# A change to a kernel

A Trainium2 kernel in Tile. Each change is traced through the code before it is run; then its result is given, and at the end why.

## The inputs

From the reference program:

~~~python
D_MODEL = 1024
BATCH = 1
SEQ = 512
DEPTH = 2
DN_HEADS = 8
DN_HEAD_DIM = 128
DN_WIDTH = DN_HEADS * DN_HEAD_DIM
DN_CONV = 4
DN_CHUNK = 64
DA_HEADS = 12
DA_HEAD_DIM = 64
DA_WIDTH = DA_HEADS * DA_HEAD_DIM
DA_PATTERNS = ((128, 1), (512, 4), (2048, 16))
DA_BLOCK = 128
ALIBI_MAX_EXP = 8.0
D_FF = 2816
MACARON_WEIGHT = 0.5
NORM_EPS = 1e-6
N_ADA = 9
IN_SPLITS = (3 * DN_WIDTH, DN_WIDTH, DN_HEADS, DN_HEADS,
             DA_WIDTH, DA_WIDTH, DA_WIDTH, D_MODEL, D_MODEL)
IN_COLS = 3 * DN_WIDTH + DN_WIDTH + 2 * DN_HEADS + 3 * DA_WIDTH + 2 * D_MODEL
kernel_name = "hybrid_deltanet_dilated_attn_macaron_adaln"
_drawn_inputs = setup_inputs
def setup_inputs(seed: int = 0) -> dict:
    key = jax.random.key(seed)
    ks = jax.random.split(key, 24)
    f32 = jnp.float32
    D = D_MODEL
    def nrm(k, shape, scale):
        return jax.random.normal(k, shape, f32) * scale
    x = nrm(ks[0], (BATCH, SEQ, D), 1.0)
    c = nrm(ks[1], (BATCH, D), 1.0)
    ada_w = nrm(ks[2], (DEPTH, D, N_ADA * D), 0.5 * D ** -0.5)
    ada_b = nrm(ks[3], (DEPTH, N_ADA * D), 0.02)
    ln_ffn1 = 1.0 + nrm(ks[4], (DEPTH, D), 0.02)
    ln_mix = 1.0 + nrm(ks[5], (DEPTH, D), 0.02)
    ln_ffn2 = 1.0 + nrm(ks[6], (DEPTH, D), 0.02)
    ffn1_wg = nrm(ks[7], (DEPTH, D, D_FF), D ** -0.5)
    ffn1_wu = nrm(ks[8], (DEPTH, D, D_FF), D ** -0.5)
    ffn1_wd = nrm(ks[9], (DEPTH, D_FF, D), D_FF ** -0.5)
    w_in = nrm(ks[10], (DEPTH, D, IN_COLS), D ** -0.5)
    conv_w = nrm(ks[11], (DEPTH, DN_CONV, 3 * DN_WIDTH), DN_CONV ** -0.5)
    a_log = jnp.log(jax.random.uniform(ks[12], (DEPTH, DN_HEADS), f32, 1.0, 16.0))
    dt = jnp.exp(jax.random.uniform(ks[13], (DEPTH, DN_HEADS), f32,
                                    math.log(1e-3), math.log(1e-1)))
    dt_bias = dt + jnp.log(-jnp.expm1(-dt))
    dn_norm = 1.0 + nrm(ks[14], (DEPTH, DN_HEAD_DIM), 0.02)
    w_a = nrm(ks[15], (DEPTH, DN_WIDTH, D), DN_WIDTH ** -0.5)
    w_b = nrm(ks[16], (DEPTH, DA_WIDTH, D), DA_WIDTH ** -0.5)
    w_o = nrm(ks[17], (DEPTH, D, D), D ** -0.5)
    ffn2_wg = nrm(ks[18], (DEPTH, D, D_FF), D ** -0.5)
    ffn2_wu = nrm(ks[19], (DEPTH, D, D_FF), D ** -0.5)
    ffn2_wd = nrm(ks[20], (DEPTH, D_FF, D), D_FF ** -0.5)
    final_norm = 1.0 + nrm(ks[21], (D,), 0.02)
    return {"x": x, "c": c, "ada_w": ada_w, "ada_b": ada_b,
            "ln_ffn1": ln_ffn1, "ln_mix": ln_mix, "ln_ffn2": ln_ffn2,
            "ffn1_wg": ffn1_wg, "ffn1_wu": ffn1_wu, "ffn1_wd": ffn1_wd,
            "w_in": w_in, "conv_w": conv_w, "a_log": a_log, "dt_bias": dt_bias,
            "dn_norm": dn_norm, "w_a": w_a, "w_b": w_b, "w_o": w_o,
            "ffn2_wg": ffn2_wg, "ffn2_wu": ffn2_wu, "ffn2_wd": ffn2_wd,
            "final_norm": final_norm}
def setup_inputs(seed=0):
    import zlib
    import numpy as np
    out = dict(_drawn_inputs(seed))
    spreads = {}
    factors = {'ln_ffn1': 8.0, 'ln_mix': 8.0, 'ln_ffn2': 8.0, 'dn_norm': 8.0, 'final_norm': 2.75}
    for name, (base, spread) in spreads.items():
        noise = np.random.default_rng([zlib.crc32(name.encode()), seed]).standard_normal(out[name].shape)
        drawn = base * np.exp(spread * noise) if base else spread * noise
        out[name] = __import__('jax').numpy.asarray(drawn.astype(out[name].dtype))
    for name, factor in factors.items():
        out[name] = (out[name] * factor).astype(out[name].dtype)
    return out
~~~

## The kernel

This version passes the check below. Parts that the changes do not touch are left out, as marked.

~~~python
import math
from contextlib import ExitStack
import concourse.bass as bass
import concourse.tile as tile
from concourse import mybir
from concourse._compat import with_exitstack
F32 = mybir.dt.float32
F32R = mybir.dt.float32r
I32 = mybir.dt.int32
AF = mybir.ActivationFunctionType
OP = mybir.AluOpType
AX = mybir.AxisListType
PSUM = bass.MemoryType.PSUM
DRAM = bass.MemoryType.DRAM
L = 2
D = 1024
S = 512
NF = 8
FF = 22
NT = 4
DH = 8
EPS = 1e-6
JOIN = (2, 1, 1, 1, 1, 1, 1, 0)
TAIL = 4
LAT, MARGIN = 150, 200
SUMS, SPREAD = 24, 54
NBIG = 84
AHEAD = 1.75
CHUNKS = ((0, 6), (6, 12), (12, 16), (16, 22))
T_BA = -1
T_DA = 32
T_GA = 50
T_GB = 58
MIX = ([("head", i) for i in range(4)] + [("pair", 0), ("pair", 1), ("head", 4), ("pair", 2), ("head", 5),
                                          ("pair", 3), ("head", 6), ("pair", 4), ("head", 7), ("pair", 5)])
def ffn_order(first):
    seq = [("gu", i) for i in range(first)]
    nxt = first
    for ci, (lo, hi) in enumerate(CHUNKS):
        while nxt < min(hi + 1, FF):
            seq.append(("pair", nxt))
            nxt += 2
        seq.append(("down", ci))
    return seq
def first_gu(l, f):
    return 6 if (l, f) == (0, 0) else 4
@with_exitstack
def trunk(ctx: ExitStack, tc: tile.TileContext, x, c, ada_w, ada_b, ln, w_gu, w_dn, w_in, w_ba, conv_w,
# ... lines 49 to 51 left out
    const = ctx.enter_context(tc.tile_pool(name="const", bufs=1))
    wp = ctx.enter_context(tc.tile_pool(name="wp", bufs=1))
    bigp = ctx.enter_context(tc.tile_pool(name="bigp", bufs=NBIG))
    dnp = ctx.enter_context(tc.tile_pool(name="dnp", bufs=1))
    sp = ctx.enter_context(tc.tile_pool(name="sp", bufs=2))
    psp = ctx.enter_context(tc.tile_pool(name="psp", bufs=8, space=PSUM))
    drp = ctx.enter_context(tc.tile_pool(name="drp", bufs=2, space=DRAM))
    uid = [0]
    def nm(s):
        uid[0] += 1
        return f"{s}_{uid[0]}"
    def big(s, shape=(128, 512), dt=F32):
        return bigp.tile(list(shape), dt, name=nm(s), tag="big")
    def bank(s, shape=(128, 512)):
        return psp.tile(list(shape), F32, name=nm(s), tag="ps")
    def small(s, shape, dt=F32, bufs=2):
        return sp.tile(list(shape), dt, name=nm(s), tag=s, bufs=bufs)
    clock, ready = {"S": 0.0, "D": 0.0}, {}
    est = {"mark": 0.0}
    PRICE = {"V": (66, 1.042), "A": (93, 0.83), "P": (150, 2.1)}
    class Engine:
        def __init__(self, key, engine):
            self.key, self.engine = key, engine
            clock[key] = 0.0
# ... lines 76 to 99 left out
    V, A, P, T = (Engine(k_, e_) for k_, e_ in zip("VAPT", (nc.vector, nc.scalar, nc.gpsimd, nc.tensor)))
    def load(out, in_):
        clock["S"] = max(clock["S"], clock["T"], ready.get(in_.tensor.name, 0.0) + LAT) + 475
        clock["D"] = max(clock["D"], clock["S"] + 650) + 4 * math.prod(out.shape) / 360
        ready[out.tensor.name] = clock["D"] + 500
        est["mark"] = max(est["mark"], clock["D"] + 500)
        nc.sync.dma_start(out=out, in_=in_)
    cm = const.tile([128, 4, 128], F32, name="cm")
    triu, after, ident, onesm = (cm[:, i, :] for i in range(4))
    caT = [None, None]
    h = [big("h") for k in range(NF)]
    sel = const.tile([128, 16], F32, name="sel")
    after_r = const.tile([128, 128], F32R, name="after_r")
    lnt = const.tile([128, 3 * L, NF], F32, name="lnt")
    fin = const.tile([128, NF], F32, name="fin")
    adab = const.tile([128, L, 72], F32, name="adab")
    mod = const.tile([128, L, 72], F32, name="mod")
    acc2 = const.tile([128, L, 72, 2], F32, name="acc2")
    cw = const.tile([128, L, 24, 4], F32, name="cw")
    dnn = const.tile([128, L], F32, name="dnn")
    alog = const.tile([128, L, DH], F32, name="alog")
    dtb = const.tile([128, L, DH], F32, name="dtb")
# ... lines 122 to 124 left out
    def c_load():
        for i in range(2):
            caT[i] = big("ca")
            nc.sync.dma_start(out=caT[i], in_=bass.AP(tensor=c.tensor, offset=c.offset + 512 * i,
                                                      ap=[[0, 128], [1, 512]]))
    def c_silu():
        for i in range(2):
            t = big("ct")
            A.activation(out=t, in_=caT[i], func=AF.Tanh, scale=0.5)
            V.scalar_tensor_tensor(out=caT[i], in0=t, scalar=1.0, in1=caT[i], op0=OP.add, op1=OP.mult)
# ... lines 135 to 156 left out
    def run(lane, gen):
        lanes[lane].append([gen, 0.0])
    def tick():
        for n in lanes:
            step(n)
        ada_tick()
    def drain(*names):
        while any(lanes[n] for n in names):
            t = clock["T"]
            for n in lanes:
                step(n)
            if clock["T"] == t:
                clock["T"] += 100
# ... lines 170 to 208 left out
    st = {"load": 0, "split": 0, "use": 0, "ahead": 3, "lead": 0, "raw": 4}
    raws, splits, sums, pend = {}, {}, {}, []
    ADD_AGE = 3
    def w_load():
# ... lines 213 to 218 left out
        if narrow:
            raws[n] = wp.tile([128, nk, 32], F32, name=nm("wb"), tag="wb", bufs=1)
# ... lines 221 to 239 left out
    def w_add(age=0):
        while pend and pend[0][0] >= age:
            _, out, src = pend.pop(0)
            nc.gpsimd.dma_start(out=out, in_=src, accum_op=OP.add)
        for p in pend:
            p[0] += 1
    def weight(job):
        return 4 if job[1] is None else 1
    def halves(r):
        wh, wl = big("wh", (128, r.shape[1], 128), F32R), big("wl", (128, r.shape[1], 128), F32R)
        A.activation(out=wh, in_=r, func=AF.Copy)
        V.tensor_tensor(out=wl, in0=r, in1=wh.bitcast(F32), op=OP.subtract)
        return wh, wl
    def w_sums(n):
        while st["load"] <= n + 1:
            w_load()
        w_add()
        (a11, a12), (s1, a22) = (raws[i] for i in (n, n + 1))
        s2, s4 = (big(f"ws{i}", (128, 4, 128)) for i in (2, 4))
        P.tensor_tensor(out=s2, in0=s1, in1=a11, op=OP.add)
        P.tensor_tensor(out=s4, in0=a12, in1=s2, op=OP.add)
        sums[n] = [s1, s2, *sums[n], s4]
# ... lines 262 to 268 left out
        for n_, j_ in jobs[st["split"]:st["split"] + 4]:
# ... lines 270 to 292 left out
    def w_fill():
        while len(raws) < st["raw"] and st["load"] < len(units):
            w_load()
    def w_ahead(lead):
        while st["split"] < len(jobs) and st["lead"] < lead:
            w_split()
    def w_get(key, ahead=None, part=None):
        job = jobs[st["use"]]
        ahead = st["ahead"] if ahead is None else ahead
        assert units[job[0]][0] == key and job[1] == part, (units[job[0]][0], key, job, part)
        while st["split"] <= st["use"]:
            if ahead < 0:
                break
            w_split()
        st["use"] += 1
        st["lead"] -= weight(job)
        w_ahead(4 * ahead)
        return splits.pop(job)
    Q = 3
    def mm_list(lst, q=Q):
        for i, (ps, lhsT, rhs, start, stop) in enumerate(lst):
            T.matmul(ps, lhsT=lhsT, rhs=rhs, start=start, stop=stop, skip_group_check=q != Q)
            if i % q == q - 1:
                tick()
    def passes(w, xs, ks, sl=slice(0, S)):
        return ([(w[k][0], xs[k][0][:, sl]) for k in ks] + [(w[k][1], xs[k][0][:, sl]) for k in ks]
                + [(w[k][0], xs[k][1][:, sl]) for k in ks])
    def dense(key, xs):
        w = w_get(key)
        ps = bank("mm")
        lst = passes(w, xs, range(len(xs)))
        mm_list([(ps, a, b, i == 0, i == len(lst) - 1) for i, (a, b) in enumerate(lst)])
        return ps
    def dense_pair(keys, us, ts):
        X, Y, Z = bank("mX"), bank("mY"), bank("mZ")
# ... lines 328 to 330 left out
        def b(k0, sl):
            return [(us[k][0][:, sl], us[k][1][:, sl]) for k in range(k0, k0 + 4)]
        def copy(out, ps):
            A.activation(out=out, in_=ps[:, lo], func=AF.Copy)
        def add(out, ps):
            V.tensor_tensor(out=out, in0=ps[:, lo], in1=out, op=OP.add)
        def copy_add(out, ps):
            copy(c3, ps)
            V.tensor_tensor(out=out, in0=c3, in1=out, op=OP.add)
# ... lines 340 to 349 left out
        return c1, c2
    def dense_late(keys, xs):
        ws = [w_get(k_) for k_ in keys]
        pss = [bank("mm") for _ in keys]
        n = len(xs) - 1
        for w, ps in zip(ws, pss):
            lst = passes(w, xs, range(n))
            mm_list([(ps, a, b, i == 0, False) for i, (a, b) in enumerate(lst)])
        for w, ps in zip(ws, pss):
            lst = passes(w, xs, [n])
            mm_list([(ps, a, b, False, i == 2) for i, (a, b) in enumerate(lst)])
        return pss
# ... lines 362 to 374 left out
    NADA = 4
    def ada_load():
        n = ada["load"]
        if n < len(ada_seq):
            l, col, i = ada_seq[n]
            r = big("ad")
            load(out=r, in_=ada_w[l, col][:, 512 * i:512 * i + 512])
            ada_raw[n] = r
            ada["load"] += 1
    def ada_step(split=False):
        n = ada["pos"]
        while ada["load"] < min(n + (NADA if ada["rate"] > 0 else 1), ada["stop"]):
# ... lines 387 to 397 left out
    def ada_tick():
        if ada["rate"] <= 0 or ada["pos"] >= ada["stop"]:
            return
        ada["cnt"] += ada["rate"]
        while ada["cnt"] >= 1 and ada["pos"] < ada["stop"]:
            ada["cnt"] -= 1
            ada_step()
    def ada_need(l, g):
        sl = slice(8 * g, 8 * g + 8)
        last = max(i for i, (l_, c_, _) in enumerate(ada_seq) if l_ == l and sl.start <= c_ < sl.stop)
        while ada["pos"] <= last:
            ada_step()
        m = mod[:, l, sl]
        V.tensor_tensor(out=m, in0=acc2[:, l, sl, 0], in1=acc2[:, l, sl, 1], op=OP.add)
        V.tensor_tensor(out=m, in0=m, in1=adab[:, l, sl], op=OP.add)
        return m
# ... lines 414 to 424 left out
        for _ in range(iters):
# ... lines 426 to 437 left out
    def rsqrt_small(E, v, n, s):
        for y in rsqrt_ops(E, v, n, s):
            pass
        return y
    nacc = {}
    HALF = [slice(0, 256), slice(256, 512)]
    def norm_sq(k, sl=slice(0, S)):
        if k == 0:
            nacc["t"] = big("acc")
        sq = nacc["t"] if k == 0 else big("sq")
        A.activation(out=sq[:, sl], in_=h[k][:, sl], func=AF.Square)
        def add():
            if k:
                V.tensor_tensor(out=nacc["t"][:, sl], in0=nacc["t"][:, sl], in1=sq[:, sl], op=OP.add)
        return add
    def norm_acc(k, adds):
        adds.append(norm_sq(k))
        if len(adds) > 1:
            adds.pop(0)()
    class Norm:
        def __init__(self, t0, n):
            self.t0, self.n, self.acc = t0, n, nacc["t"]
        def sums(self):
            self.ps = bank("ns")
            self.b = self.ps[:, :128 * self.n] if self.n < NT else bank("nb")
            c0 = 128 * self.n if self.n < NT else 0
            for i in range(self.n):
                t = self.t0 + i
                T.matmul(self.ps[:, c0 + i:c0 + i + 1], lhsT=self.acc[:, 128 * t:128 * t + 128],
                         rhs=onesm[:, 0:1], start=True, stop=True)
            self.src = self.ps[:, c0:c0 + self.n]
        def newton(self):
            v = small("nv", [128, self.n])
            V.tensor_scalar(out=v, in0=self.src, scalar1=1.0 / D, scalar2=EPS, op0=OP.mult, op1=OP.add)
            yield
            it = rsqrt_ops(V, v, self.n, "nr")
            for y in it:
                self.r = y
                yield
        def spread(self):
            for i in range(self.n):
                T.matmul(self.b[:, 128 * i:128 * i + 128], lhsT=self.r[:, i:i + 1].to_broadcast([128, 128]),
                         rhs=ident, start=True, stop=True)
    def gains(l, i):
        sh, sc = ada_need(l, 3 * i), ada_need(l, 3 * i + 1)
        G = small("G", [128, NF], bufs=4)
        V.scalar_tensor_tensor(out=G, in0=sc, scalar=1.0, in1=lnt[:, 3 * l + i, :], op0=OP.add, op1=OP.mult)
        return G, sh
    def u_ops(k, u, sl, b, G, sh, y=None):
        n = sl.stop - sl.start
        y1, y = big("y1"), big("y")[:, :n] if y is None else y[:, sl]
        V.tensor_tensor(out=y1[:, :n], in0=h[k][:, sl], in1=b, op=OP.mult)
        A.activation(out=u[0][:, sl], in_=y1[:, :n], func=AF.Identity, scale=G, bias=sh)
        P.tensor_scalar(out=y, in0=y1[:, :n], scalar1=G, scalar2=sh, op0=OP.mult, op1=OP.add)
        def low():
            V.tensor_tensor(out=u[1][:, sl], in0=y, in1=u[0][:, sl].bitcast(F32), op=OP.subtract)
        return y, low
    def halves_sums(ys):
        lo, hi = HALF
        h12 = dnp.tile([128, 4, 2, 256], F32R, name=nm("th"), tag="MT")
        l12 = dnp.tile([128, 4, 2, 256], F32R, name=nm("tl"), tag="W")
        h34 = [dnp.tile([128, 2, 2, 256], F32R, name=nm("th"), tag=t_) for t_ in ("bt", "R")]
        ts = [[None] * 4 for _ in range(4)]
        l34 = [None] * 4
        def make(k0):
            for k in range(k0, 4, 2):
# ... lines 504 to 507 left out
                E = (P, V)[k0]
# ... lines 509 to 524 left out
    def pull(gen, n=1):
        for _ in range(n):
            next(gen, None)
    def tail(keys, xs, gt, nxt, Gs, adds):
        o0 = NF - len(keys)
        ws = [w_get(k_, ahead=len(keys) - 1 - i) for i, k_ in enumerate(keys)]
# ... lines 531 to 533 left out
        def mms(j, hf):
            lst = passes(ws[j], xs, range(nk), HALF[hf])
            return [(pss[j][:, HALF[hf]], a, b, i == 0, i == len(lst) - 1) for i, (a, b) in enumerate(lst)]
        def upd(j, hf):
            o, sl = o0 + j, HALF[hf]
            V.scalar_tensor_tensor(out=h[o][:, sl], in0=pss[j][:, sl], scalar=gt[:, o:o + 1], in1=h[o][:, sl],
                                   op0=OP.mult, op1=OP.add)
            return norm_sq(o, sl)
# ... lines 542 to 551 left out
        def to(pos):
            nonlocal at
            mm_list(rest[at:pos])
            at = pos
# ... lines 556 to 566 left out
        def scaled(E, k, hf):
            z = zs[4 * hf + k // 2][:, k % 2, :]
            if E is A:
                A.activation(out=z, in_=h[k][:, HALF[hf]], func=AF.Copy, scale=fin[:, k:k + 1])
            else:
                E.tensor_scalar(out=z, in0=h[k][:, HALF[hf]], scalar1=fin[:, k:k + 1], scalar2=None, op0=OP.mult)
        def result(k, b, hf):
            z = zs[4 * hf + k // 2]
            V.tensor_tensor(out=z, in0=z, in1=b[:, None, :].to_broadcast([128, 2, 256]), op=OP.mult)
            nc.sync.dma_start(out=out[k:k + 2, :, HALF[hf]].rearrange("k p s -> p k s"), in_=z)
# ... lines 577 to 604 left out
        us = [(big("uh", dt=F32R), big("ul", dt=F32R)) for _ in range(NF)]
        narrow = [k_[0] == "in" and k_[2] == T_BA for k_ in nxt[2]]
        ys = {}
        yt = [big("y") for _ in range(NF)] if not any(narrow) else [None] * NF
        def first(k, hf):
            for w, p, thin in zip(nws, pn, narrow):
                if thin:
                    for j in range(k - 3, k + 1) if k % 4 == 3 else ():
                        c = slice(32 * (j % 4), 32 * (j % 4) + 32)
                        T.matmul(p[c, HALF[hf]], lhsT=w[:, j, :], rhs=ys.pop(j),
                                 start=j < 4, stop=j >= 4)
                else:
                    for part in range(2):
                        T.matmul(p[:, HALF[hf]], lhsT=w[k][part], rhs=us[k][0][:, HALF[hf]],
                                 start=k == 0 and part == 0, stop=False)
        def late(hf):
            return [(p[:, HALF[hf]], w[k][0], us[k][1][:, HALF[hf]], False, k == NF - 1)
                    for w, p, thin in zip(nws, pn, narrow) if not thin for k in range(NF)]
        def uo(k, hf):
            ys[k], low = u_ops(k, us[k], HALF[hf], (n0, n1)[hf].b, G[:, k:k + 1], sh[:, k:k + 1], yt[k])
            return low
        g1 = n1.newton()
        low = None
        for k in range(NF):
            nlow = uo(k, 0)
            if k == 1:
                adds.append(upd(TAIL - 1, 1))
                adds.pop(0)()
            if k == 2:
                adds.pop(0)()
            if k >= 4:
                pull(g1)
# ... lines 637 to 663 left out
    def start(l, keys):
# ... lines 665 to 667 left out
        def loads(k):
            if k < NF:
                ada_load()
                ada_load()
                for _ in range(JOIN[k]):
                    w_load()
                ada_load()
                ada_load()
# ... lines 676 to 693 left out
        def y1():
            if len(y1s) < NF:
                t = big("y1")
                V.tensor_tensor(out=t, in0=h[len(y1s)], in1=nm_.b, op=OP.mult)
                y1s.append(t)
        def mm(j, q, part, x):
            T.matmul(pss[j], lhsT=ws[j][q][part], rhs=us[q][x], start=q == part == x == 0,
                     stop=q == NF - 1 and x == 1)
        def joining(k):
            for _ in range(JOIN[k]):
                w_split(load=False)
                ws.append(w_get(keys[len(ws)], ahead=-1))
        def scales(k):
            for _ in range(2):
                ada_step(split=True)
        scales(0)
        for k in range(NF):
# ... lines 711 to 750 left out
            for j in range(now):
                mm(j, k, 0, 1)
        A.activation(out=after_r, in_=after, func=AF.Copy)
        V.tensor_tensor(out=sel, in0=ident[:, 0:16], in1=ident[:, 32:48], op=OP.add)
        for g in (64, 96):
# ... lines 756 to 759 left out
    def split(y, s):
        hi, lo = big(s + "h", dt=F32R), big(s + "l", dt=F32R)
        A.activation(out=hi, in_=y, func=AF.Copy)
        V.tensor_tensor(out=lo, in0=y, in1=hi.bitcast(F32), op=OP.subtract)
        return hi, lo
    def ffn(l, f, us, pss, ts, nxt):
        act = {}
        st.update(ahead=AHEAD, raw=4)
        ada.update(rate=0.13, stop=min(len(ada_seq), 144 * l + 96 * f + 80))
        if (l, f) != (0, 0):
            ada["rate"] = 0.0
            c_load()
            def late():
                for _ in range(24):
                    yield False
                c_silu()
                ada["rate"] = 0.13
            run("post", late())
        seq = ffn_order(first_gu(l, f))
        def gate(cs, done):
            for c_, sign in zip(cs, (0.5, -0.5)):
                t = big("t")
                A.activation(out=t, in_=c_, func=AF.Tanh, scale=sign)
                yield
                V.scalar_tensor_tensor(out=c_, in0=t, scalar=1.0, in1=c_, op0=OP.add, op1=OP.mult)
                done.append(c_)
                yield
        def product(i, gs, done, ups):
            for j, (c_, y) in enumerate(zip(gs, ups)):
                while len(done) <= j:
                    yield False
                V.tensor_tensor(out=y, in0=c_, in1=y, op=OP.mult)
                yield
                act[i + j] = split(y, "a")
                yield
# ... lines 795 to 797 left out
        for (pg, _), t in zip(there, tanhs):
            A.activation(out=t, in_=pg, func=AF.Tanh, scale=0.5)
        for (pg, pu), t, y in zip(there, tanhs, ys):
            V.scalar_tensor_tensor(out=t, in0=t, scalar=1.0, in1=pg, op0=OP.add, op1=OP.mult)
            V.tensor_tensor(out=y, in0=t, in1=pu, op=OP.mult)
        for i, y in enumerate(ys):
            act[i] = split(y, "a")
        for kind, i in seq[len(there):]:
# ... lines 806 to 822 left out
            else:
# ... lines 824 to 828 left out
                lo, hi = CHUNKS[i]
                xs = [act.pop(j) for j in range(lo, hi)]
                last = i == len(CHUNKS) - 1
                st["ahead"] = 4 if last else AHEAD
                if last:
                    ada["rate"] = 0.0
# ... lines 835 to 837 left out
                while o < (NF - TAIL if last else NF):
                    if last and o:
                        st["ahead"] = 3 + o
                    if last and o == 0:
                        pd = dense_late([("dn", l, f, i, q) for q in range(3)], xs)
                    else:
                        pd = [dense(("dn", l, f, i, o), xs)]
                    for p in pd:
                        V.scalar_tensor_tensor(out=h[o], in0=p, scalar=gt[:, o:o + 1], in1=h[o],
# ... lines 847 to 849 left out
                        o += 1
        return tail([("dn", l, f, i, q) for q in range(NF - TAIL, NF)], xs, gt, nxt, Gs, adds)
    def mixer(l, us, pss, _, nxt):
        hd = {}
        sc = {}
        def g_chain(pba):
            ba = big("ba")
            A.activation(out=ba, in_=pba, func=AF.Copy)
            yield
            pt = bank("bat", [128, NT, 16])
            for t in range(NT):
                T.matmul(pt[:, t, :], lhsT=ba[:, 128 * t:128 * t + 128], rhs=sel, start=True, stop=True)
            yield
            eb = small("eb", [128, NT, DH])
            A.activation(out=eb, in_=pt[:, :, :DH], func=AF.Exp, scale=-1.0)
            xa = small("xa", [128, NT, DH])
            V.tensor_tensor(out=xa, in0=pt[:, :, DH:], in1=dtb[:, l:l + 1, :].to_broadcast([128, NT, DH]),
                            op=OP.add)
            na = small("na", [128, NT, DH])
            V.scalar_tensor_tensor(out=na, in0=xa, scalar=-1.0, in1=xa, op0=OP.mult, op1=OP.min)
            V.tensor_scalar(out=xa, in0=xa, scalar1=0.0, scalar2=None, op0=OP.max)
            ea = small("ea", [128, DH])
            A.activation(out=ea, in_=alog[:, l, :], func=AF.Exp)
            en = small("en", [128, NT, DH])
            A.activation(out=en, in_=na, func=AF.Exp)
            P.tensor_scalar(out=eb, in0=eb, scalar1=1.0, scalar2=None, op0=OP.add)
            P.tensor_scalar(out=ea, in0=ea, scalar1=-1.0, scalar2=None, op0=OP.mult)
            yield
            beta = small("beta", [128, NT, DH])
            V.reciprocal(out=beta, in_=eb)
            dn_ = small("dn_", [128, NT, DH])
            P.tensor_scalar(out=dn_, in0=en, scalar1=2.0, scalar2=None, op0=OP.add)
            yield
            V.reciprocal(out=dn_, in_=dn_)
            P.tensor_tensor(out=en, in0=en, in1=dn_, op=OP.mult)
            P.tensor_tensor(out=dn_, in0=en, in1=en, op=OP.mult)
            p = small("pl", [128, NT, DH])
            P.tensor_scalar(out=p, in0=dn_, scalar1=2.0 / 15, scalar2=2.0 / 13, op0=OP.mult, op1=OP.add)
            for n in (11, 9, 7, 5, 3, 1):
                P.tensor_tensor(out=p, in0=p, in1=dn_, op=OP.mult)
                P.tensor_scalar(out=p, in0=p, scalar1=2.0 / n, scalar2=None, op0=OP.add)
            P.tensor_tensor(out=p, in0=p, in1=en, op=OP.mult)
            P.tensor_tensor(out=p, in0=p, in1=xa, op=OP.add)
            g = small("g", [128, NT, DH])
            P.tensor_tensor(out=g, in0=p, in1=ea[:, None, :].to_broadcast([128, NT, DH]), op=OP.mult)
            yield
            pg = bank("gs", [128, 3, NT, DH])
            for i, m in enumerate((triu, after, onesm)):
                T.matmul(pg[:, i], lhsT=m, rhs=g, start=True, stop=True)
            yield
            ex = small("ex", [128, 3, NT, DH])
            A.activation(out=ex, in_=pg, func=AF.Exp)
            neg = small("neg", [128, NT, DH])
            V.tensor_scalar(out=neg, in0=ex[:, 0], scalar1=-1.0, scalar2=None, op0=OP.mult)
            gh, gl = small("gh", [128, NT, DH], F32R), small("gl", [128, NT, DH], F32R)
            A.activation(out=gh, in_=g, func=AF.Copy)
            P.tensor_tensor(out=gl, in0=g, in1=gh.bitcast(F32), op=OP.subtract)
            sc.update(beta=beta, g=(gh, gl), eg=ex[:, 0], ed=ex[:, 1], el=ex[:, 2], neg=neg)
        def qkv(kind, hh, ps):
            base = {"q": 0, "k": 8, "v": 16}[kind]
            w = cw[:, l, base + hh, :]
            y = big("cy")
            A.activation(out=y, in_=ps, func=AF.Copy, scale=w[:, 3:4])
            yield
            for j in range(1, 4):
# ... lines 915 to 928 left out
        def head_prep(hh, MT, i, ds_m):
            while ("v", hh) not in hd or "neg" not in sc or (hh >= 4 and "inv" not in hd):
                yield False
            kT, qT, vT, sqq = hd["k", hh], hd["q", hh], hd["v", hh], hd.pop(("sqq", hh))
            pk = bank("pk", [128, NT, 128])
            for t in range(NT):
# ... lines 935 to 941 left out
            A.activation(out=sqk, in_=pk, func=AF.Square)
            kt = big("kt", (128, NT, 128))
            A.activation(out=kt, in_=pk, func=AF.Copy)
            ss = small("ss", [128, 2 * NT])
            V.tensor_reduce(out=ss[:, :NT], in_=sqk, axis=AX.X, op=OP.add)
# ... lines 947 to 952 left out
            pd = bank("pd", [128, NT, 128])
            for i_, g in enumerate(gu):
                T.matmul(pd, lhsT=after_r, rhs=g, start=i_ == 0, stop=i_ == 1)
            P.tensor_scalar(out=ss, in0=ss, scalar1=4 * EPS, scalar2=None, op0=OP.add)
# ... lines 957 to 969 left out
            E = big("E", (128, NT, 128))
# ... lines 971 to 979 left out
            hd["vt", hh] = vt
            P.tensor_tensor(out=kt, in0=kt, in1=ced.unsqueeze(2).to_broadcast([128, NT, 128]), op=OP.mult)
            hd["kt", hh] = kt
            yield
            pm = bank("pm", [128, NT, 128])
# ... lines 985 to 1001 left out
        def inverse(MT, W, ds_m, second):
            while second and "scan" not in hd:
                yield False
            bt = dnp.tile([64, 32, 32], F32, name=nm("bt"), tag="bt")
            R = dnp.tile([64, 32, 32], F32, name=nm("R"), tag="R")
# ... lines 1007 to 1012 left out
            for j in range(31):
                n, m = 31 - j, j + 1
                tmp = dnp.tile([64, 256], F32, name=nm("tmp"), tag="tmp")
# ... lines 1016 to 1020 left out
            RT = dnp.tile([64, 32, 32], F32, name=nm("RT"), tag="bt")
# ... lines 1022 to 1024 left out
            for src in (R, RT):
                ds_ = drp.tile([4, 16, 32, 32], F32, name=nm("ds"), tag="ds2")
# ... lines 1027 to 1029 left out
            X = dnp.tile([128, 16, 64], F32, name=nm("X"), tag="R")
            P.memset(X, 0.0)
            yield
            for ds_, dst, wide in zip(dss, (X, W), (False, True)):
                for b in range(4):
                    c0 = 32 * b if wide else 32 * (b % 2)
# ... lines 1036 to 1044 left out
            Y = big("Y", (128, 16, 32))
            A.activation(out=Y[32:64], in_=py[32:64], func=AF.Copy)
            V.tensor_copy(out=Y[96:128], in_=py[96:128])
            yield
# ... lines 1049 to 1059 left out
            for s in (0, 64):
                A.activation(out=X[s + 32:s + 64, :, 0:32], in_=p1[s + 32:s + 64], func=AF.Copy, scale=-1.0)
                V.tensor_scalar(out=W[s:s + 32, :, s + 32:s + 64], in0=p2[s:s + 32], scalar1=-1.0,
                                scalar2=None, op0=OP.mult)
            yield
            Ys = []
            for q in range(2):
# ... lines 1067 to 1073 left out
                Y = big("Y2", (128, 8, 64))
                (A.activation(out=Y[64:128], in_=py[64:128], func=AF.Copy) if q == 0 else
                 V.tensor_copy(out=Y[64:128], in_=py[64:128]))
                Ys.append(Y)
            yield
            for q in range(2):
# ... lines 1080 to 1083 left out
                yield
                (A.activation(out=W[0:64, 8 * q:8 * q + 8, 64:128], in_=pw[0:64], func=AF.Copy, scale=-1.0)
                 if q == 0 else
                 V.tensor_scalar(out=W[0:64, 8 * q:8 * q + 8, 64:128], in0=pw[0:64], scalar1=-1.0,
                                 scalar2=None, op0=OP.mult))
            yield
        def scan(heads, W):
            st_ = None
            n = len(heads)
            for t in range(NT):
                tt = slice(128 * t, 128 * t + 128)
                if t:
                    p1 = bank("p1", [128, 4, 128])
                    for i, hh in enumerate(heads):
                        T.matmul(p1[:, i, :], lhsT=hd["k", hh][:, tt], rhs=st_[:, i, :], start=True, stop=True)
                    yield
                    R = big("R", (128, 4, 128))
                    for i, hh in enumerate(heads):
                        V.scalar_tensor_tensor(out=R[:, i, :], in0=p1[:, i, :], scalar=sc["neg"][:, t, hh:hh + 1],
                                               in1=hd["vt", hh][:, t, :], op0=OP.mult, op1=OP.add)
                    po = bank("po", [128, 4, 128])
                    for i, hh in enumerate(heads):
                        T.matmul(po[:, i, :], lhsT=hd["q", hh][:, tt], rhs=st_[:, i, :], start=True, stop=True)
                    yield
                pw = bank("pw", [128, 4, 128])
                for i, hh in enumerate(heads):
                    T.matmul(pw[:, i, :], lhsT=W[:, 4 * i + t, :],
                             rhs=R[:, i, :] if t else hd["vt", hh][:, t, :], start=True, stop=True)
                if t:
                    o = big("o", (128, 4, 128))
                    for i, hh in enumerate(heads):
                        A.activation(out=o[:, i, :], in_=po[:, i, :], func=AF.Copy,
                                     scale=sc["eg"][:, t, hh:hh + 1])
                yield
                w = big("w", (128, 4, 128))
                A.activation(out=w, in_=pw, func=AF.Copy)
                yield
                if t < NT - 1:
                    pst = bank("pst", [128, 4, 128])
                    for i, hh in enumerate(heads):
                        T.matmul(pst[:, i, :], lhsT=hd["kt", hh][:, t, :], rhs=w[:, i, :], start=True, stop=True)
                    yield
                    new = big("st", (128, 4, 128))
                    if t == 0:
                        A.activation(out=new, in_=pst, func=AF.Copy)
                    else:
                        for i, hh in enumerate(heads):
                            V.scalar_tensor_tensor(out=new[:, i, :], in0=st_[:, i, :],
                                                   scalar=sc["el"][:, t, hh:hh + 1], in1=pst[:, i, :],
                                                   op0=OP.mult, op1=OP.add)
                    st_ = new
                po2 = bank("po2", [128, 4, 128])
                for i, hh in enumerate(heads):
                    T.matmul(po2[:, i, :], lhsT=hd["qk", hh][:, t, :], rhs=w[:, i, :], start=True, stop=True)
                yield
                if t:
                    V.tensor_tensor(out=o, in0=o, in1=po2, op=OP.add)
                else:
                    o = big("o", (128, 4, 128))
                    A.activation(out=o, in_=po2, func=AF.Copy)
                hd["o", heads[0], t] = o
                sq = big("osq", (128, 4, 128))
# ... lines 1146 to 1153 left out
            rq = small("rqs", [128, 4, NT])
            for i, hh in enumerate(heads):
                P.tensor_copy(out=rq[:, i, :], in_=hd["rq", hh])
            ss = hd["ss", h0]
# ... lines 1158 to 1165 left out
            for t in range(NT):
                o = hd["o", h0, t]
                V.tensor_tensor(out=o, in0=o, in1=ro[:, :, t:t + 1].to_broadcast([128, 4, 128]), op=OP.mult)
                if h0 == 0:
                    yield
                    od = drp.tile([128, 4, 128], F32, name=nm("od"), tag="od", bufs=4)
# ... lines 1172 to 1174 left out
        def post(heads):
            if heads[0] == 0:
# ... lines 1177 to 1179 left out
                    hd["o", 0, t] = o
                yield
            for i, hh in enumerate(heads):
                pt = bank("pt", [128, NT, 128])
                for t in range(NT):
                    T.transpose(pt[:, t, :], hd["o", heads[0], t][:, i, :], ident)
                yield
                y = big("oy")
                V.scalar_tensor_tensor(out=y, in0=pt.rearrange("p a b -> p (a b)"), scalar=dnh[:, :],
                                       in1=hd["z", hh], op0=OP.mult, op1=OP.mult)
                hd["oa", hh] = split(y, "oa")
                yield
        def heads2(ps, kd):
            mine, other = (slice(0, 64), slice(64, 128)), (slice(64, 128), slice(0, 64))
            hi = [big(kd + "c", dt=F32R) for a in range(2)]
            for a in range(2):
                A.activation(out=hi[a][mine[a]], in_=ps[mine[a]], func=AF.Copy)
            if kd == "aq":
                rest = big(kd + "r", dt=F32R)
                for a in range(2):
                    V.tensor_tensor(out=rest[mine[a]], in0=ps[mine[a]], in1=hi[a][mine[a]].bitcast(F32),
                                    op=OP.subtract)
                for a in range(2):
                    load(out=hi[a][other[a]].bitcast(F32), in_=rest[mine[a]].bitcast(F32))
                return hi, None
            lo = [big(kd + "l", dt=F32R) for a in range(2)]
            for a in range(2):
                V.tensor_tensor(out=lo[a][mine[a]], in0=ps[mine[a]], in1=hi[a][mine[a]].bitcast(F32),
                                op=OP.subtract)
            for x in (hi, lo):
                for a in range(2):
                    load(out=x[a][other[a]].bitcast(F32), in_=x[a][mine[a]].bitcast(F32))
            return hi, lo
        def attn():
            def bias(p):
                if "al" not in pr.setdefault(p, {}):
                    pr[p]["al"] = [big("al") for a in range(2)]
                    for a in range(2):
                        load(out=pr[p]["al"][a], in_=alibi[2 * p + a])
            items = [(p, qt, a) for p in range(6) for qt in range(NT) for a in range(2)]
            N = len(items)
            pr, it = {}, {}
            for i in range(N + 5):
                if 4 <= i < N + 4:
                    x = it[i - 4]
                    x["PT"] = big("PT", (128, NT, 128))
                    n_ = items[i - 4][1] + 1
                    A.activation(out=x["PT"][:, :n_, :], in_=x["pT"][:, :n_, :], func=AF.Copy)
                if 1 <= i < N + 1:
                    p, qt, a = items[i - 1]
                    x, n = it[i - 1], (qt + 1) * 128
                    ps, sn, mx = x["s"], big("sn"), small("mx", [128, 1])
                    V.tensor_tensor_reduce(out=sn[:, :n], in0=ps[:, :n], in1=pr[p]["al"][a][:, 512 - n:],
                                           op0=OP.add, op1=OP.min, scale=-0.125, scalar=3.0e38, accum_out=mx)
                    ls, rl = small("ls", [128, 1]), small("rl", [128, 1])
                    A.activation(out=sn[:, :n], in_=sn[:, :n], func=AF.Exp, scale=-1.0, bias=mx, accum_out=ls)
                    V.reciprocal(out=rl, in_=ls)
                    V.tensor_scalar(out=sn[:, :n], in0=sn[:, :n], scalar1=rl, scalar2=None, op0=OP.mult)
                    x["sn"] = sn
                yield [it[i - 3]["sn"]] if 3 <= i < N + 3 else False
                if 3 <= i < N + 3:
                    p, qt, a = items[i - 3]
                    x = it[i - 3]
                    x["pT"] = bank("aT", [128, NT, 128])
                    for kt in range(qt + 1):
                        T.transpose(x["pT"][:, kt, :], x["sn"][:, kt * 128:kt * 128 + 128], ident)
                both = 5 <= i < N + 5 and items[i - 5][2] == 1
                yield [it[i - 5]["PT"]] if both else False
                if both:
                    p, qt, _ = items[i - 5]
                    xs, r = (it.pop(i - 6), it.pop(i - 5)), pr[p]
                    if qt == 0:
                        r["ob"] = bank("ob")
                    for kt in range(qt + 1):
                        for a, x in enumerate(xs):
                            T.matmul(r["ob"][64 * a:64 * a + 64, qt * 128:qt * 128 + 128],
                                     lhsT=r["v"][:, kt, 64 * a:64 * a + 64], rhs=x["PT"][:, kt, :],
                                     start=kt == 0, stop=kt == qt)
                    if qt == NT - 1:
                        if p < 5:
                            o_ = big("ob")
                            A.activation(out=o_, in_=r["ob"], func=AF.Copy)
                        else:
                            o_ = split(r["ob"], "ob")
                        hd["ob", p] = o_
                if i < N:
                    p, qt, a = items[i]
                    if (qt, a) == (NT - 1, 0) and p < 5:
                        bias(p + 1)
                    if (qt, a) == (0, 0):
                        while ("av", p) not in hd:
                            yield False
                        yield [hd["av", p], *hd["aq", p][0], *hd["ak", p][0], *hd["ak", p][1]]
                        r = pr.setdefault(p, {})
                        bias(p)
                        pv = bank("pav", [128, NT, 128])
                        for t in range(NT):
                            T.transpose(pv[:, t, :], hd["av", p][:, 128 * t:128 * t + 128], ident)
                        r["v"] = big("avt", (128, NT, 128))
                        A.activation(out=r["v"], in_=pv, func=AF.Copy)
                    n = (qt + 1) * 128
                    ps = bank("as")
                    qs = slice(qt * 128, n)
                    for j in range(2):
                        T.matmul(ps[:, :n], lhsT=hd["aq", p][0][a][:, qs], rhs=hd["ak", p][j][a][:, :n],
                                 start=j == 0, stop=j == 1)
                    it[i] = {"s": ps}
                yield [it[j][n_] for j, n_ in ((i, "s"), (i - 3, "pT")) if 0 <= j < N]
        st.update(ahead=2, raw=3)
        dnh = small("dnh", [128, 1])
        V.tensor_scalar(out=dnh, in0=dnn[:, l:l + 1], scalar1=0.5, scalar2=None, op0=OP.mult)
        run("dn0", g_chain(pss.pop(0)))
        hs = drp.tile([NF, 128, S], F32, name=nm("hs"), tag="hs")
        for k in range(NF):
            nc.gpsimd.dma_start(out=hs[k], in_=h[k])
        grp = {}
        for kind, i in MIX:
            if kind == "head":
                if i % 4 == 0:
                    grp = dict(MT=dnp.tile([128, 16, 128], F32, name=nm("MT"), tag="MT"),
                               W=dnp.tile([128, 16, 128], F32, name=nm("W"), tag="W"),
                               ds=drp.tile([4, 16, 32, 32], F32, name=nm("dsm"), tag="dsm"))
                for kd, base in (("k", 8), ("q", 0), ("v", 16)):
                    ps = pss.pop(0) if pss else dense(("in", l, base + i), us)
                    run("post", qkv(kd, i, ps))
                lane = f"dn{i // 4}"
                run(lane, head_prep(i, grp["MT"], i % 4, grp["ds"]))
                if i % 4 == 3:
                    run(lane, inverse(grp["MT"], grp["W"], grp["ds"], i > 4))
                    run(lane, scan(list(range(i - 3, i + 1)), grp["W"]))
            else:
                for b, kd in enumerate(("aq", "ak", "av")):
                    ps = dense(("in", l, T_DA + 6 * b + i), us)
                    if kd == "av":
                        hd[kd, i] = big(kd)
                        A.activation(out=hd[kd, i], in_=ps, func=AF.Copy)
                    else:
                        hd[kd, i] = heads2(ps, kd)
                if i == 0:
                    run("at", attn())
        sg = []
        for o in range(8):
            if o == 7:
                obs = [split(hd["ob", p], "ob") for p in range(4)]
            ps = dense(("in", l, T_GB + o), us)
            t = big("sg")
            A.activation(out=t, in_=ps, func=AF.Tanh, scale=0.5)
            sg.append(t)
        drain("at")
        obs += [split(hd["ob", 4], "ob"), hd["ob", 5]]
        c_load()
        c_silu()
        ada.update(rate=0.18, stop=144 * l + 128)
        for o in range(8):
            ps = dense(("b", l, o), obs)
# ... lines 1335 to 1365 left out
        o = 0
        st["ahead"] = 4
        while o < NF - TAIL:
            if o:
                st["ahead"] = 3 + o
            pd = (dense_late([("o", l, q) for q in range(3)], ms) if o == 0 else [dense(("o", l, o), ms)])
            for p in pd:
# ... lines 1373 to 1383 left out
def kernel(x, c, ada_w, ada_b, ln_ffn1, ln_mix, ln_ffn2, ffn1_wg, ffn1_wu, ffn1_wd, w_in, conv_w,
# ... lines 1385 to 1389 left out
    ins = {k: np.asarray(v) for k, v in dict(
        x=x, c=c, ada_w=ada_w, ada_b=ada_b, wg1=ffn1_wg, wu1=ffn1_wu, wd1=ffn1_wd, wg2=ffn2_wg,
        wu2=ffn2_wu, wd2=ffn2_wd, w_in=w_in, w_a=w_a, w_b=w_b, w_o=w_o).items()}
    def cols(w):
        l_, k_, m_ = w.shape
        return np.ascontiguousarray(
            w.reshape(l_, k_ // 128, 128, m_ // 128, 128).transpose(0, 3, 2, 1, 4)).reshape(
                l_, m_ // 128, 128, k_)
    def per_part(v):
        v = np.asarray(v)
        v = v.reshape(v.shape[:-1] + (v.shape[-1] // 128, 128))
        return np.ascontiguousarray(np.moveaxis(v, -1, 0))
# ... lines 1402 to 1408 left out
    for f in range(2):
        for i, nme in enumerate("gu"):
            gu[:, f, :, i] = cols(ins[f"w{nme}{f + 1}"])
    arrays["w_gu"] = gu
# ... lines 1413 to 1422 left out
    arrays["dn_norm"] = np.ascontiguousarray(np.asarray(dn_norm).T)
    for n_ in ("w_a", "w_b", "w_o"):
        arrays[n_] = cols(ins[n_])
    arrays["final_norm"] = per_part(final_norm)
    i_ = np.arange(128)[:, None]
# ... lines 1428 to 1434 left out
    arrays["cmask"] = np.ascontiguousarray(np.stack(
        [j_[:, None] <= j_[None, :], j_[:, None] > j_[None, :], np.eye(128), np.ones((128, 128))],
        axis=1).astype(f32))
    nc = _bacc.Bacc("TRN2", target_bir_lowering=False, num_devices=1)
    feed, args = {}, []
    for name, a in arrays.items():
        a = np.ascontiguousarray(a)
        feed[f"in_{name}_dram"] = a
        args.append(nc.dram_tensor(f"in_{name}_dram", a.shape, mybir.dt.from_np(a.dtype), kind="ExternalInput").ap())
    args.append(nc.dram_tensor("out_0_dram", (NF, 128, S), F32, kind="ExternalOutput").ap())
# ... lines 1445 to 1453 left out
~~~

## The check

Each version is built for the chip and then run in the instruction-level simulator with its race detector on. The run must end, and the outputs must be finite and agree with the reference within bounds. A version can fail by a data race, a semaphore race, a deadlock, NaN or inf, wrong values, a read of memory that it has not written, or a refusal by the build. The simulator fills memory that was never written with NaN and refuses most reads of bytes that still belong to an earlier tile. Tile gives a tile its slot at its first write; tiles of one tag take their slots in the order in which the code first writes them, while other ready work may be reordered; a deadlock over slots is found when the kernel is built.

## Change 1, to the kernel above

~~~diff
--- before.py
+++ after.py
@@ -1222,9 +1222,13 @@
             for i in range(N + 5):
                 if 4 <= i < N + 4:
                     x = it[i - 4]
-                    x["PT"] = big("PT", (128, NT, 128))
-                    n_ = items[i - 4][1] + 1
-                    A.activation(out=x["PT"][:, :n_, :], in_=x["pT"][:, :n_, :], func=AF.Copy)
+                    p, qt, a = items[i - 4]
+                    if qt % 2 == 0:
+                        pr[p]["PT", a, qt // 2] = [big("PT", (128, 2, 256)) for _ in range(qt // 2 + 1)]
+                    for j, t in enumerate(pr[p]["PT", a, qt // 2]):
+                        n_ = min(2, qt + 1 - 2 * j)
+                        A.activation(out=t[:, :n_, 128 * (qt % 2):128 * (qt % 2) + 128],
+                                     in_=x["pT"][:, 2 * j:2 * j + n_, :], func=AF.Copy)
                 if 1 <= i < N + 1:
                     p, qt, a = items[i - 1]
                     x, n = it[i - 1], (qt + 1) * 128
@@ -1243,17 +1247,19 @@
                     x["pT"] = bank("aT", [128, NT, 128])
                     for kt in range(qt + 1):
                         T.transpose(x["pT"][:, kt, :], x["sn"][:, kt * 128:kt * 128 + 128], ident)
-                both = 5 <= i < N + 5 and items[i - 5][2] == 1
-                yield [it[i - 5]["PT"]] if both else False
+                both = 5 <= i < N + 5 and items[i - 5][1] % 2 == 1 and items[i - 5][2] == 1
+                yield pr[items[i - 5][0]]["PT", 1, items[i - 5][1] // 2] if both else False
                 if both:
                     p, qt, _ = items[i - 5]
-                    xs, r = (it.pop(i - 6), it.pop(i - 5)), pr[p]
-                    if qt == 0:
+                    r = pr[p]
+                    if qt == 1:
                         r["ob"] = bank("ob")
                     for kt in range(qt + 1):
-                        for a, x in enumerate(xs):
-                            T.matmul(r["ob"][64 * a:64 * a + 64, qt * 128:qt * 128 + 128],
-                                     lhsT=r["v"][:, kt, 64 * a:64 * a + 64], rhs=x["PT"][:, kt, :],
+                        q0 = 128 * (kt == qt)
+                        for a in range(2):
+                            T.matmul(r["ob"][64 * a:64 * a + 64, qt * 128 - 128 + q0:qt * 128 + 128],
+                                     lhsT=r["v"][:, kt, 64 * a:64 * a + 64],
+                                     rhs=r["PT", a, qt // 2][kt // 2][:, kt % 2, q0:],
                                      start=kt == 0, stop=kt == qt)
                     if qt == NT - 1:
                         if p < 5:
@@ -1285,7 +1291,7 @@
                                  start=j == 0, stop=j == 1)
                     it[i] = {"s": ps}
                 yield [it[j][n_] for j, n_ in ((i, "s"), (i - 3, "pT")) if 0 <= j < N]
-        st.update(ahead=2, raw=3)
+        st.update(ahead=2, raw=2)
         dnh = small("dnh", [128, 1])
         V.tensor_scalar(out=dnh, in0=dnn[:, l:l + 1], scalar1=0.5, scalar2=None, op0=OP.mult)
         run("dn0", g_chain(pss.pop(0)))
~~~

### Trace

1. The diff, hunk by hunk.
- Hunk 1: the per-item `PT` tile [128,4,128] is replaced by lists `pr[p]["PT", a, qt // 2]` of `big` tiles [128,2,256], created at even qt. ScalarE copies from the `aT` bank fill column half `qt % 2`.
- Hunk 2: `both` fires only at odd qt and a == 1. The bank `ob` is taken at qt == 1. The PV matmuls cover two query blocks (256 columns), with `q0` narrowing the diagonal one. The `it.pop` calls go.
- Hunk 3: `st["raw"]` goes from 3 to 2 in the mixer, so `w_fill` prefetches fewer raw weights.

2. The copies by hand, for one p and a. Each tile holds 2 × 256 × 4 = 2048 B per partition, the size of the default `big` tile.
- qt=0: one tile T0; j=0, n_=min(2,1)=1; writes T0[:,0,0:128] from pT[:,0].
- qt=1: n_=2; writes T0[:,0:2,128:256] from pT[:,0:2].
- qt=2: tiles U0, U1; j=0, n_=2 gives U0[:,0:2,0:128] from pT[:,0:2]; j=1, n_=1 gives U1[:,0,0:128] from pT[:,2].
- qt=3: U0[:,0:2,128:256] from pT[:,0:2]; U1[:,0:2,128:256] from pT[:,2:4].
Every pT block read has index at most qt, which `for kt in range(qt + 1): T.transpose(...)` wrote. T0[:,1,0:128] and U1[:,1,0:128] are never written.

3. Do the matmuls read those two holes? At qt=1: kt=0 has q0=0 and reads T0[:,0,0:256], both halves written; kt=1 has q0=128 and reads T0[:,1,128:256]. At qt=3: kt=0,1 read U0[:,0,:] and U0[:,1,:], kt=2 reads U1[:,0,:], and kt=3 reads U1[:,1,128:]. `q0 = 128 * (kt == qt)` skips both holes.

4. Shapes and meaning. The output columns are `qt * 128 - 128 + q0 : qt * 128 + 128`: at qt=1, 0:256 then 128:256; at qt=3, 256:512 three times then 384:512. Widths are 256 or 128, equal to the rhs width, inside one 512-column bank. Query block 0 sums kt=0; block 1 sums kt=0,1; block 2 sums kt=0..2; block 3 sums kt=0..3. These are the causal sums of the old code. Column half 0 of a tile is the even query block and lands on the lower 128 output columns. Operands are fp32 SBUF, with unit step along the row. `lhsT` has 64 columns for 64 output partitions starting at 0 or 64.

5. Are the tiles written before the first read, under the right key? Items of one p are indexed m = 2·qt + a. The copy of item m is traced at i = m+4, at the top of the trip. `both` fires at m=3 (i=7) and m=7 (i=11). At i=7, the copies of m=0..3 were traced at i=4..7. At i=11, those of m=4..7 were traced at i=8..11. The last item, m=47, is copied at i=51 and used at i=52 < N+5 = 53. A correction to the offsets: `both` uses `items[i - 5]`, so m=3 fires at i=8 and m=7 at i=12, one trip after the last copy. `pr[p]` is created by `setdefault` at i = 8p, before i = 8p+4. Keys carry a and `qt // 2` inside the dict of p, so pairs do not overwrite each other. `p, qt, a` assigned in hunk 1 are reassigned by each later block before use. The yield still gives a list of tiles; its consumer `step` is left out. The missing `it.pop` only keeps Python references; release follows a tile's last accessor.

6. Written-bits in bank `ob`. The Trainium skill, page "PSUM — Partial Sum Buffer", states that a first matmul clears the bits of the whole bank on the quadrants it writes, and that later ones add where the bit is set. Can one start wipe an open group? a=0 writes partitions 0-63 (quadrants 0,1) and a=1 writes 64-127 (quadrants 2,3), so the two interleaved starts clear disjoint quadrants. At qt=1, kt=0 sets the bits on 0:256, and kt=1 adds on 128:256. At qt=3, kt=0 clears the bits and writes 256:512; the data in 0:256 is finished and stays. kt=1,2 add on 256:512 and kt=3 adds on 384:512. The numbers are right under the bit rule. The final copy at `qt == NT - 1` reads all 512 columns, all written.

7. The group flags. The `stop` matmul now covers only half the columns of its `start` matmul; columns 0:128 and 256:384 never see `stop=True`. The same PSUM page says the last flag has no effect on hardware. `mm_list` passes `skip_group_check`, so a group check exists, and this direct `T.matmul` does not skip it. Per half of the partitions, the sequence in the bank is start, stop, then start, middle, middle, stop, so a check kept per bank and quadrant balances. A check that demands equal output ranges would refuse. The Trainium skill does not say what that check compares, and its code is not printed.

8. PSUM banks and engines. The `ps` tag has 8 slots. `ob` is first written at i = 8p+8 instead of 8p+6 and released after i = 8p+12, so it lives shorter. `aT` is written at i = m+3 and read at m+4, now by up to two consecutive ScalarE copies, both reads. Copies into T0 at qt=1 write other columns than those at qt=0, and precede every read; Tile places those waits. ScalarE reads `ob` only after the last matmul. Bank pressure does not rise.

9. Slots of tag `big` (84). Old: two `PT` tiles were live at each `both`. New: T0 for a=0,1 are first written at 8p+4 and 8p+5 and freed by the matmuls at 8p+8. U0,U1 for a=0 are first written at the top of 8p+8, before those matmuls, giving 4 live. At 8p+9, four U tiles are live until 8p+12. There the next pair's T0 is written first, giving 5. The peak grows by 3, and the tiles are held longer. Can a first write wait on a release behind it in queue order? That happens only with all 84 slots taken. Hunk 3 lowers prefetch by one raw unit; `w_load` is partly left out, so the slots freed cannot be counted, and neither can the total. `w_sums` loads what it needs itself through `while st["load"] <= n + 1: w_load()`, so raw=2 does not starve it. The slot question stays open.

10. Weighing. Coverage, indices, written-bits and ordering all close on printed lines. The riskiest new access is the rhs read of tiles with unwritten corners, closed by `q0 = 128 * (kt == qt)`. Two risks rest on unseen code: a slot deadlock from three more live `big` tiles, and a group check on the narrowed `stop` matmul. Neither is shown by the printed lines, so the forecast is a pass, with the deadlock as the likelier alternative.

Verdict before the run: it passes the check (chance of passing: 69 in 100).

### Result

The version passed the check. It also gave the right result on a Trainium2 chip.

## Why change 1 passed

A near version read memory that it had not written, or went out of bounds:

~~~text
RuntimeError: Attempt to read data for sbuf tensor PT_1382_6114 (id: 1244) accessed memory that's potentially conflicting with
  - wl_1284_5799 (line 64, id: 1170)
~~~

From that version to this one:

~~~diff
--- before.py
+++ after.py
@@ -1225,6 +1225,6 @@
                     p, qt, a = items[i - 4]
                     if qt % 2 == 0:
-                        pr[p]["PT", a] = [big("PT", (128, 2, 256)) for _ in range(qt // 2 + 1)]
-                    for j, t in enumerate(pr[p]["PT", a]):
+                        pr[p]["PT", a, qt // 2] = [big("PT", (128, 2, 256)) for _ in range(qt // 2 + 1)]
+                    for j, t in enumerate(pr[p]["PT", a, qt // 2]):
                         n_ = min(2, qt + 1 - 2 * j)
                         A.activation(out=t[:, :n_, 128 * (qt % 2):128 * (qt % 2) + 128],
@@ -1249,5 +1249,5 @@
                         T.transpose(x["pT"][:, kt, :], x["sn"][:, kt * 128:kt * 128 + 128], ident)
                 both = 5 <= i < N + 5 and items[i - 5][1] % 2 == 1 and items[i - 5][2] == 1
-                yield pr[items[i - 5][0]]["PT", 1] if both else False
+                yield pr[items[i - 5][0]]["PT", 1, items[i - 5][1] // 2] if both else False
                 if both:
                     p, qt, _ = items[i - 5]
@@ -1260,5 +1260,5 @@
                             T.matmul(r["ob"][64 * a:64 * a + 64, qt * 128 - 128 + q0:qt * 128 + 128],
                                      lhsT=r["v"][:, kt, 64 * a:64 * a + 64],
-                                     rhs=r["PT", a][kt // 2][:, kt % 2, q0:],
+                                     rhs=r["PT", a, qt // 2][kt // 2][:, kt % 2, q0:],
                                      start=kt == 0, stop=kt == qt)
                     if qt == NT - 1:
~~~

The weak place is the name under which the PV matmuls find their tiles. The rule comes from the code: a dict lookup binds whichever tile the key holds when the line is traced.

For p = 0, the copy block handles `items[i - 4]` at the top of a trip, and `both` handles `items[i - 5]` later in that trip. At i = 8 the copy serves qt = 2, a = 0, so `qt % 2 == 0` creates two new tiles and fills only columns 0:128. The matmuls of that trip serve qt = 1.

In the near version the key `["PT", a]` was replaced at that point. `r["PT", a][kt // 2][:, kt % 2, q0:]` with a = 0, kt = 0 then read columns 0:256 of the new tile, whose columns 128:256 are written only at i = 10. The message fits: a `PT` tile is read over bytes still belonging to an earlier `big` tile, `wl_1284_5799`. It does not name the reader; the `rhs` of this matmul line is the only printed read of a `PT` tile. That version on a chip: not run.

With `qt // 2` in the key, qt = 1 reads entry 0 while qt = 2 fills entry 1. `q0 = 128 * (kt == qt)` skips the corners that are never written.

The trace in hindsight. Step 5 decided it with "Keys carry a and `qt // 2`", without tying the key to the same-trip overlap at i = 8, which step 9 noted only for slots; step 3 closed the corners. Step 5 first put `both` at i = 7 and i = 11, which is false; it corrected this itself to i = 8 and i = 12.

Step 5, "created by `setdefault` at i = 8p": for p ≥ 1, `bias(p + 1)` creates it at 8p − 2. Step 9, "two `PT` tiles were live at each `both`": three at most, since the next item's copy comes first. "The peak grows by 3" and step 10's "three more": 5 − 3 = 2.

Steps 7 and 9 rested on an unprinted group check and left-out `w_load` lines. The result settles both: the version passed with the narrowed `stop` matmul, and the build found no slot deadlock.

To carry over. When a change makes tiles outlive one trip of a software-pipelined loop and keeps them in a dict, run the trip offsets by hand. Check that no earlier stage rebinds the key before the later stage of the same trip looks it up.
